# A change to a kernel

A Trainium2 kernel in raw Bass. Each change is traced through the code before it is run; then its result is given, and at the end why.

## The inputs

From the reference program:

~~~python
D_MODEL = 1024
BATCH = 1
SEQ = 256
DEPTH = 2
CONV_DIM = 512
CONV_WIDTH = 3
RET_HEADS = 4
RET_HEAD_DIM = 128
RET_DIM = RET_HEADS * RET_HEAD_DIM
GLA_HEADS = 4
GLA_KEY_HEAD_DIM = 64
GLA_VAL_HEAD_DIM = 128
GLA_KEY_DIM = GLA_HEADS * GLA_KEY_HEAD_DIM
GLA_VAL_DIM = GLA_HEADS * GLA_VAL_HEAD_DIM
GLA_GATE_RANK = 16
GLA_GATE_TAU = 16.0
N_BRANCHES = 3
CHUNK = 64
D_FF = (((8 * D_MODEL + 2) // 3 + 255) // 256) * 256
ROPE_BASE = 10000.0
EPS = 1e-6
IN_COLS = 3 * CONV_DIM + 4 * RET_DIM + 2 * GLA_KEY_DIM + 2 * GLA_VAL_DIM + GLA_GATE_RANK + N_BRANCHES * D_MODEL
GRID_W = 64
CTX_LEN = 256
CONV_K = 31
MLSTM_HEADS = 4
MLSTM_DIM = 1024
MLSTM_HEAD_DIM = MLSTM_DIM // MLSTM_HEADS
MLSTM_CHUNK = 64
M_INIT = -1e30
ATTN_HEADS = 8
ATTN_KV_HEADS = 2
ATTN_GROUP = ATTN_HEADS // ATTN_KV_HEADS
ATTN_HEAD_DIM = 64
ATTN_DIM = ATTN_HEADS * ATTN_HEAD_DIM
KV_DIM = ATTN_KV_HEADS * ATTN_HEAD_DIM
Q_BLOCK = 128
ROPE_THETA = 10000.0
D_FF_2 = 2816
FFN_CONV_K = 3
N_BRANCH = 3
def setup_inputs(seed=0):
    out = dict(first_inputs(seed))
    for name, value in second_inputs(seed + 1).items():
        if name != "x":
            out[name + "_2"] = value
    return out
def setup_inputs(seed=0):
    import zlib
    import numpy as np
    out = dict(_drawn_inputs(seed))
    spreads = {}
    factors = {'ada_b_2': 4.141,
     'norm1_w_2': 8.0,
     'norm2_w_2': 8.0,
     'branch_gate_b_2': 8.0,
     'conv_dw_b_2': 8.0,
     'conv_ln_w_2': 8.0,
     'conv_ln_b_2': 8.0,
     'mlstm_norm_w_2': 8.0,
     'q_norm_w_2': 8.0,
     'k_norm_w_2': 8.0,
     'ffn_conv_b_2': 8.0}
    for name, (base, spread) in spreads.items():
        noise = np.random.default_rng([zlib.crc32(name.encode()), seed]).standard_normal(out[name].shape)
        drawn = base * np.exp(spread * noise) if base else spread * noise
        out[name] = jnp.asarray(drawn.astype(out[name].dtype))
    for name, factor in factors.items():
        out[name] = (out[name] * factor).astype(out[name].dtype)
    return out
~~~

## The kernel

This version passes the check below. Parts that the changes do not touch are left out, as marked.

~~~python
import numpy as np
import concourse.bass as bass
from concourse import mybir
from concourse.alu_op_type import AluOpType as ALU
F32 = mybir.dt.float32
F32R = mybir.dt.float32r
I32 = mybir.dt.int32
ACT = mybir.ActivationFunctionType
AX_X = mybir.AxisListType.X
P = 128
D = 1024
KD = D // P
SEQ = 256
T2 = 2 * SEQ
X_PIECES = 4
CTX, LAT = (0, SEQ), (SEQ, T2)
DEPTH = 2
# ... lines 18 to 24 left out
NFF = FF // P
FF_HALF = NFF // 2
# ... lines 27 to 29 left out
AH, AKV, AD = 8, 2, 64
AG = AH // AKV
# ... lines 32 to 35 left out
UNIT = 8
RAW, SPLIT = 3, 4
W_SLOTS = 4
MODS = 6
ADA_LAYER = MODS * KD
ADA_UNITS = DEPTH * ADA_LAYER
ADA_SLOTS = 6
# ... lines 43 to 58 left out
    for place, n in enumerate(spread(KD, FFNS[3:NFF - 3])):
# ... lines 60 to 63 left out
    at, n = [], ADA_FROM[l]
# ... lines 65 to 70 left out
for _l in range(DEPTH):
    _free = 0
    for _place, _units in enumerate(ADA_AT[_l]):
        for _u in _units:
            if _u % KD == KD - 1 and _place < POST2:
                _next = [p for p in GATES + FFNS if p > _place and p >= _free]
                ROWS_AT[_l, _next[0]] = TURN_AT[_l, _next[1]] = MOD_AT[_l, _next[2]] = _u // KD
# ... lines 78 to 96 stand in the diff
        self.k = len(rows)
        self.wide = len(cols) // P
def span(start, n=P):
# ... lines 100 to 141 left out
        for step, i in mixer2(l):
# ... lines 143 to 163 left out
        for half in range(2):
# ... lines 165 to 240 left out
TILES = stream_tiles()
N_BLOCKS = sum(t.k * t.wide for t in TILES)
N_UNITS = N_BLOCKS // UNIT
assert N_BLOCKS % UNIT == 0
def pack_weights(inputs):
# ... lines 246 to 258 left out
    for t in TILES:
        w = inputs[t.array][t.layer]
        if t.array == "w_attn_out_2":
            order = [r for j in range(AG) for r in span(j * AD, AD) + span((j + AG) * AD, AD)]
# ... lines 263 to 270 left out
    at, out = 0, {}
# ... lines 272 to 305 left out
    for key, (at, n) in VEC.items():
# ... lines 307 to 316 left out
        elif name in ("q_norm_w_2", "k_norm_w_2"):
# ... lines 318 to 330 left out
    def at(name):
        return c[:, CONST[name][0]:CONST[name][0] + CONST[name][1]]
# ... lines 333 to 356 left out
    half = RD // 2
# ... lines 358 to 369 left out
class Expect:
    def __init__(self, engine):
        self.engine, self.seen = engine, {}
    def need(self, sem, more=1):
        self.seen[sem.name] = self.seen.get(sem.name, 0) + more
        self.engine.wait_ge(sem, self.seen[sem.name])
    def later(self, sem, more):
        self.seen[sem.name] = self.seen.get(sem.name, 0) + more
        return self.seen[sem.name]
class Chain:
    def __init__(self, engine, sem):
        self.engine, self.sem, self.n = engine, sem, 0
    def do(self, instruction):
        instruction.then_inc(self.sem, 1)
        self.n += 1
        return self.n
    def settle(self, n=None):
# ... lines 387 to 393 stand in the diff
class Place:
    def __init__(self):
        self.first_out, self.first_block, self.outs = [], [], []
        self.bank, self.before, last_out = [], [], {}
# ... lines 398 to 434 left out
PLACE = Place()
FFN2_AT = [next(i for i, t in enumerate(TILES) if t.name == "fa" and t.layer == l) for l in range(DEPTH)]
def load_order():
# ... lines 438 to 441 left out
    def unit_after(i):
        return (PLACE.first_block[i] + TILES[i].k * TILES[i].wide - 1) // UNIT - 1
    order = [(n - RAW - SPLIT, 0, n) for n in range(N_UNITS)]
    for l in range(DEPTH):
        def at(place):
            if place in GATES:
                return unit_after(tile_of[l, "branch"][place])
            if place < FFNS[0]:
                return unit_after(tile_of[l, "out"][KD - 1])
            if place in FFNS:
                return unit_after(tile_of[l, "ffu"][place - FFNS[0]])
            return unit_after(tile_of[l, "ffd"][KD - 1])
# ... lines 454 to 467 stand in the diff
    names = set()
    class Region:
# ... lines 470 to 492 left out
    silu_c = sbuf.put("silu_c", [P, KD, 2])
    eps = sbuf.put("eps", [P, 1])
    raw = sbuf.put("raw", [P, RAW, UNIT * P])
    w_hi = sbuf.put("w_hi", [P, SPLIT, UNIT * P], F32R)
    w_lo = sbuf.put("w_lo", [P, SPLIT, UNIT * P], F32R)
    xs = sbuf.put("xs", [P, KD, T2])
    at_h_hi = sbuf.at
    at_h_lo = at_h_hi + 4 * KD * T2
    hl = sbuf.put("hl", [P, 2, KD, T2], F32R)
# ... lines 502 to 507 left out
    work = R0.view().put("work", [P, KD, T2])
# ... lines 509 to 602 left out
    late_acc = e.put("late_acc", [P, 2, 2, T2])
    late_turned = e.put("late_turned", [P, 2, 2, T2])
# ... lines 605 to 613 left out
    hid2 = r.put("hid2", [P, 2, FF_HALF, T2], F32R)
# ... lines 615 to 619 left out
    ident, ones = c_("ident"), c_("ones")
# ... lines 621 to 632 left out
    banks = [nc.alloc_psum_tensor(f"bank{i}", [P, T2], F32) for i in range(8)]
    STAT, X = banks[2], banks[3:8]
    root_col, inv_col = sd[:, T2 - 8:T2 - 4], sd[:, T2 - 4:T2]
    token_bank = [X[0], X[1], X[3], X[4]]
    head_bank = [STAT, X[4]]
    o_rows = [X[4][:, 0:P], STAT[:, 0:P]]
    def change_row(k):
# ... lines 640 to 645 stand in the diff
    def sem(name):
        return nc.alloc_semaphore(name)
    raw_loaded = [sem(f"raw_loaded{i}") for i in range(RAW)]
    ada_loaded = [sem(f"ada_loaded{i}") for i in range(ADA_SLOTS)]
    late_loaded = [sem(f"late_loaded{i}") for i in range(LATE_SLOTS)]
    late_used, late_summed, late_folded, late_ready = [
        sem(n) for n in ("late_used", "late_summed", "late_folded", "late_ready")]
# ... lines 653 to 659 left out
    tile_done = sem("tile_done")
    tile_out = sem("tile_out")
    x_loaded = [sem(f"x_loaded{i}") for i in range(X_PIECES)]
    ctx_loaded, norm_loaded, vec_loaded, ones_loaded, cst_loaded, tables_loaded, stored = [
        sem(n) for n in ("ctx_loaded", "norm_loaded", "vec_loaded", "ones_loaded", "cst_loaded", "tables_loaded", "stored")]
    trig_args, trig_done = [
        sem(n) for n in ("trig_args", "trig_done")]
    eps_ready, half_ready, silu_c_ready = [
# ... lines 668 to 673 stand in the diff
        sem(n) for n in ("sq_ready", "stat_ready", "std_ready", "inv_ready", "inv_spread")]
    norm_rows, hi_done, h_ready = [
        sem(n) for n in ("norm_rows", "hi_done", "h_ready")]
    raw_hi, raw_ready = [
        sem(n) for n in ("raw_hi", "raw_ready")]
    rot_done, rot_used, qk_ready = [
        sem(n) for n in ("rot_done", "rot_used", "qk_ready")]
    score_done, ret_a_ready, ret_o_done, ret_o_out = [
        sem(n) for n in ("score_done", "ret_a_ready", "ret_o_done", "ret_o_out")]
    logit_done, logit_out, logit_ln = [
        sem(n) for n in ("logit_done", "logit_out", "logit_ln")]
    lev_diff, lev_exp, lev_rows, lev_done, lev_taken = [
        sem(n) for n in ("lev_diff", "lev_exp", "lev_rows", "lev_done", "lev_taken")]
    gla_o_done, gla_o_out = [
        sem(n) for n in ("gla_o_done", "gla_o_out")]
    conv_used = sem("conv_used")
    mean_done, centred = [
        sem(n) for n in ("mean_done", "centred")]
    y_rows, y_hi_done, y_ready = [
        sem(n) for n in ("y_rows", "y_hi_done", "y_ready")]
    merge_used, sum_ready, gate1_ready, ffg_ready = [
        sem(n) for n in ("merge_used", "sum_ready", "gate1_ready", "ffg_ready")]
    merged_rows, merged_hi, merged_ready = [
        sem(n) for n in ("merged_rows", "merged_hi", "merged_ready")]
    ff_rows, ff_hi, ff_ready = [
        sem(n) for n in ("ff_rows", "ff_hi", "ff_ready")]
    cin_used, cy_ready, ln_rows = [
        sem(n) for n in ("cin_used", "cy_ready", "ln_rows")]
    aq_scaled, aq_rot, aq_ready = [
        sem(n) for n in ("aq_scaled", "aq_rot", "aq_ready")]
    av_turned, av_out = [
        sem(n) for n in ("av_turned", "av_out")]
    a_score, a_neg, a_exp, a_prob = [
        sem(n) for n in ("a_score", "a_neg", "a_exp", "a_prob")]
    a_turned, a_pt, a_o_done, a_o_hi, a_o_out = [
        sem(n) for n in ("a_turned", "a_pt", "a_o_done", "a_o_hi", "a_o_out")]
    mg_turned, pre_ready, lsg_ln, lsg_ready = [
        sem(n) for n in ("mg_turned", "pre_ready", "lsg_ln", "lsg_ready")]
    fsum_done, gcol_ready, rows_turned, rows_ready, mx_split = [
        sem(n) for n in ("fsum_done", "gcol_ready", "rows_turned", "rows_ready", "mx_split")]
    m_score, m_score_out, mx_done = [
        sem(n) for n in ("m_score", "m_score_out", "mx_done")]
    w_arg, w_exp, w_ready, m_acc = [
        sem(n) for n in ("w_arg", "w_exp", "w_ready", "m_acc")]
    em_in, em_out, m_taken = [
        sem(n) for n in ("em_in", "em_out", "m_taken")]
    head_root, head_scaled, head_turned, head_lows = [
        sem(n) for n in ("head_root", "head_scaled", "head_turned", "head_low")]
    merge2_used = sem("merge2_used")
    fc_mid, fc_rows, fc_gate = [
        sem(n) for n in ("fc_mid", "fc_rows", "fc_gate")]
    ff2_rows, ff2_hi, ff2_ready = [
        sem(n) for n in ("ff2_rows", "ff2_hi", "ff2_ready")]
    dve_chain, act_chain = [
        sem(n) for n in ("dve_chain", "act_chain")]
# ... lines 729 to 743 left out
    with nc.Block() as block:
        @block.sync
        def _(sp):
# ... lines 747 to 797 left out
        def _(pool):
# ... lines 799 to 812 left out
        def _(pe):
            E = Expect(pe)
            at = {"tile": 0, "unit": -1, "stat": 0, "rows": 0}
            def wait_unit(u):
                if u > at["unit"]:
                    pe.wait_ge(lo_ready, u + 1)
                    at["unit"] = u
# ... lines 820 to 823 left out
            def product(x, c0, c1, count=1, fresh=None, late=None, more=1):
                for i_tile in range(count):
                    t, n, b = TILES[at["tile"]], PLACE.first_out[at["tile"]], PLACE.first_block[at["tile"]]
                    acc = bank_of(n)[:, c0:c1]
                    for k in range(t.k):
                        wait_unit((b + k) // UNIT)
                        slot, i = (b + k) // UNIT % SPLIT, (b + k) % UNIT
                        wh, wl = w_hi[:, slot, i * P:(i + 1) * P], w_lo[:, slot, i * P:(i + 1) * P]
# ... lines 832 to 838 left out
                        if k == t.k - 1:
                            last.then_inc(tile_done, 1)
# ... lines 841 to 843 left out
            def product_halves(x, c0, c1, count=1, fresh=None, more=1):
                for i_tile in range(count):
                    t, n, b = TILES[at["tile"]], PLACE.first_out[at["tile"]], PLACE.first_block[at["tile"]]
                    acc = bank_of(n)
                    def high(k):
# ... lines 849 to 854 left out
                    while k0 < t.k:
                        wait_unit((b + k0) // UNIT)
# ... lines 857 to 865 left out
                        if k1 == t.k:
                            last.then_inc(tile_done, 1)
                        elif (b + k1) % UNIT == 0:
                            last.then_inc(unit_used, 1)
                        k0 = k1
                    at["tile"] += 1
# ... lines 872 to 888 stand in the diff
                            last = nc.tensor.matmul(acc[:, :], wh, x[:, :, k, c0:c1], start=k == 0, stop=k == KD - 1)
                            if k == 0:
                                last = nc.tensor.matmul(acc[:, 0:SEQ], wl, x[:, 0, k, c0:c1], start=False, stop=False)
                        else:
                            nc.tensor.matmul(acc[:, c0:c1], wh, x[:, 0, k, c0:c1], start=k == 0, stop=False)
                            nc.tensor.matmul(acc[:, c0:c1], wh, x[:, 1, k, c0:c1], start=False, stop=False)
                            last = nc.tensor.matmul(acc[:, c0:c1], wl, x[:, 0, k, c0:c1], start=False, stop=k == KD - 1)
                        if k == KD - 1:
                            last.then_inc(tile_done, 1)
                at["tile"] += count
            def values(first, count=1):
                for _ in range(count):
                    t, n, b = TILES[at["tile"]], PLACE.first_out[at["tile"]], PLACE.first_block[at["tile"]]
                    for i in range(PLACE.outs[at["tile"]]):
                        acc = bank_of(n + i)[:, 0:2 * P]
                        c = first + i * P
                        for k in range(t.k):
                            u, j = (b + 2 * k) // UNIT, (b + 2 * k) % UNIT
                            wait_unit(u)
                            wh, wl = w_hi[:, u % SPLIT, j * P:(j + 2) * P], w_lo[:, u % SPLIT, j * P:(j + 2) * P]
# ... lines 909 to 911 left out
                        last.then_inc(tile_done, 1)
                    at["tile"] += 1
            def row_sum(i, n, row, c0, c1, weights=ones):
# ... lines 915 to 920 left out
                if i == n - 1:
                    last.then_inc(stat_ready, 1)
            def token_sums(bank, row, c0, c1, first, last):
                for j in range(c0 // P, c1 // P):
                    done = nc.tensor.matmul(bank[:, j * P:(j + 1) * P], row[:, j * P:(j + 1) * P], ones,
                                            start=first and j == c0 // P, stop=last, skip_group_check=True)
                return done
            def stat_free():
                if at["stat"]:
                    E.need(std_ready)
                at["stat"] += 1
            def spread_inverse(bank, c0, c1):
                E.need(inv_ready)
                for j in range(c0 // P, c1 // P):
# ... lines 935 to 940 stand in the diff
                token_sums(STAT, work[:, 0, :], c0, c1, True, False)
                for k in range(KD - single, KD):
                    E.need(sq_tile, 1 if k > KD - single else KD - single + 1)
                    last = token_sums(STAT, work[:, k, :], c0, c1, False, k == KD - 1)
                last.then_inc(stat_ready, 1)
                spread_inverse(STAT, c0, c1)
            def row_squares(rows, c0, c1):
# ... lines 948 to 950 left out
                if k == KD - 1:
                    last.then_inc(stat_ready, 1)
            def raw_rows(x, c0, c1, count):
                first = at["tile"]
                accs = [bank_of(PLACE.first_out[first + i]) for i in range(count)]
                for k in range(KD):
                    E.need(raw_ready)
                    for i, acc in enumerate(accs):
                        u = PLACE.first_block[first + i] // UNIT
                        wait_unit(u)
                        wh, wl = w_hi[:, u % SPLIT, k * P:(k + 1) * P], w_lo[:, u % SPLIT, k * P:(k + 1) * P]
# ... lines 962 to 964 left out
                        if k == KD - 1:
                            last.then_inc(tile_done, 1)
                    row_squares([k], SEQ, T2)
                at["tile"] += count
            def norm_sums(c0, c1, bank, units=(), spread_bank=None, spare=0):
# ... lines 970 to 978 left out
                last.then_inc(stat_ready, 1)
                spread_inverse(spread_bank or bank, c0, c1)
            def projected(x, l, c0, fresh, next_norm, more=1, half=None):
                if l == DEPTH - 1:
                    first = 2 if fresh is merged_ready else 0
                    if first:
                        side_by_side(x, c0, T2, first, fresh, halves=True)
                    product_halves(x, c0, T2, KD - 1 - first, fresh=None if first else fresh, more=more)
                    product(x, c0, T2)
                elif half is None:
                    product(x, c0, T2, KD, fresh=fresh, more=more)
                else:
# ... lines 991 to 998 stand in the diff
                pe.wait_ge(ada_loaded[slot], 16 * (unit // ADA_SLOTS + 1))
                if unit == 0:
# ... lines 1001 to 1020 left out
            def fold_late(half, step):
                if (half, step) in LATE_FOLD_AT:
                    part = LATE_FOLD_AT[half, step]
                    pe.wait_ge(late_summed, part + 1)
                    if part:
                        pe.wait_ge(late_ready, part)
                    first = 0 if part < 2 else 1
                    acc = STAT[:, 0:2 * KD].rearrange("p (s c) -> p s c", s=2)
                    for j in range(4):
                        last = nc.tensor.matmul(acc[32 * j:32 * j + 32, first:, :], c_("fold"),
                                                late_rows[:, first:, :, j], start=True, stop=True)
# ... lines 1032 to 1034 left out
            for l in range(DEPTH):
# ... lines 1036 to 1053 left out
                outs = {}
# ... lines 1055 to 1158 left out
                if l == DEPTH - 1:
                    pe.wait_ge(ctx_square_sum, 1)
                    nc.tensor.matmul(STAT[:, 0:SEQ], ones, work[:, 0, 0:SEQ], start=True, stop=True).then_inc(ctx_sum, 1)
# ... lines 1162 to 1166 left out
            for l in range(DEPTH):
                c0 = 0 if l < DEPTH - 1 else SEQ
                cols = slice(c0, T2)
                if l == 0:
                    norm_sums(SEQ, T2, X[4], spread_bank=STAT, spare=4)
                    pe.wait_ge(ctx_ready, KD)
                pairs, before = att_pairs(l), att_before(l)
# ... lines 1174 to 1180 stand in the diff
                        product(hl, c0, T2, 2)
                    elif step in ("q", "gate"):
                        product(hl, c0, T2)
# ... lines 1184 to 1205 left out
                    elif step == "vturn":
                        pe.wait_ge(tile_out, outs["v", 0])
# ... lines 1208 to 1210 left out
                    elif step == "gturn":
                        pe.wait_ge(tile_out, outs["mg", 0])
# ... lines 1213 to 1308 left out
                    elif step == "acc":
                        h, d, n = i
                        n_head = l * MH + h
                        if n == 0 and d == 0:
                            pe.wait_ge(tile_out, outs["mv", h])
# ... lines 1314 to 1333 left out
                    elif step == "hout":
# ... lines 1335 to 1337 left out
                        for j in range(2):
                            for q in range(c0 // P, 4):
                                last = nc.tensor.transpose(head_bank[j][:, q * P:(q + 1) * P],
# ... lines 1341 to 1360 stand in the diff
            E = Expect(act)
            C = Chain(act, act_chain)
            at = {"tile": 0, "unit": 0}
            def split_through(u):
                while at["unit"] <= min(u, N_UNITS - 1):
                    n = at["unit"]
                    act.wait_ge(raw_loaded[n % RAW], 16 * (n // RAW + 1))
                    if n >= SPLIT:
                        kind, count = PLACE.free[n - SPLIT]
                        act.wait_ge(tile_done if kind == "tile" else unit_used, count)
                    nc.scalar.activation(w_hi[:, n % SPLIT, :], raw[:, n % RAW, :], ACT.Copy).then_inc(hi_ready, 1)
                    at["unit"] += 1
            def next_tile():
                i = at["tile"]
                first, t = PLACE.first_block[i], TILES[i]
# ... lines 1376 to 1395 left out
            def square(k, src, c0, c1, done):
                nc.scalar.activation(work[:, k, c0:c1], src[:, k, c0:c1], ACT.Square).then_inc(done, 1)
# ... lines 1398 to 1422 left out
            def split_shifted(n, l, c0):
                for k in range(KD):
                    for i in range(c0 // SEQ, 2):
                        E.need(norm_rows)
                        part = slice(i * SEQ, (i + 1) * SEQ)
                        nc.scalar.activation(h_hi[:, k, part], work[:, k, part], ACT.Identity,
                                             bias=mod[:, l, 3 * n * KD + k, i:i + 1]).then_inc(hi_done, 1)
            def square_rows(with_ctx=False):
# ... lines 1431 to 1437 left out
                for f in range(KD - 1):
# ... lines 1439 to 1446 left out
                    if with_ctx and 1 <= f <= KD // 2:
                        act.wait_ge(mod_ready, MODS)
# ... lines 1449 to 1455 left out
                nc.scalar.activation(work[:, KD - 1, c0:c1], last, ACT.Square).then_inc(sq_tile, 1)
# ... lines 1457 to 1462 left out
            def square_update(c0, c1, next_norm):
                if next_norm:
                    nc.scalar.preload_act_table(ACT.Sqrt)
                outs = []
                for f in range(KD + 1):
# ... lines 1468 to 1474 stand in the diff
            E.need(eps_ready)
            c0, c1 = LAT
            def raw_high(k, l):
                nc.scalar.activation(y1_hi[:, k, :], xs[:, k, SEQ:T2], ACT.Copy, scale=v_("norm_mix_pre", l, k))\
                    .then_inc(raw_hi, 1)
            def split_rows(c0, c1, units):
                for k in range(KD):
# ... lines 1482 to 1484 left out
                    nc.scalar.activation(h_hi[:, k, c0:c1], norm_row(k), ACT.Copy).then_inc(hi_done, 1)
            for l in range(DEPTH):
                first = PLACE.first_block[at["tile"]] // UNIT
# ... lines 1488 to 1514 left out
                def square_heads(o, i):
                    nc.scalar.activation(o_sq[:, i, :], o[:, 2 * i:2 * i + 2, :], ACT.Square).then_inc(sq_ready, 1)
# ... lines 1517 to 1634 left out
            for l in range(DEPTH):
# ... lines 1636 to 1643 left out
                for step, i in mixer2(l):
# ... lines 1645 to 1702 left out
                    elif step == "att":
# ... lines 1704 to 1717 left out
                        if 2 <= i < len(pairs) + 2:
                            n = before + i - 2
                            q, j, _ = pairs[i - 2]
# ... lines 1721 to 1770 left out
                    elif step == "row":
                        if i == 0:
                            act.wait_ge(tile_done, outs["gate", (2, KD - 1)])
# ... lines 1774 to 1780 stand in the diff
                    n0 = NFF * l + FF_HALF * half
                    gate_rows2 = []
                    for t in range(FF_HALF + 2):
                        if t < FF_HALF:
# ... lines 1785 to 1800 left out
                            nc.scalar.activation(gate_rows2[t - 1], fc[:, (t - 1) % 2, 1, cols], ACT.Silu)\
                                .then_inc(fc_gate, 1)
                        if t >= 2:
# ... lines 1804 to 1810 stand in the diff
            C = Chain(dve, dve_chain)
            V = nc.vector
            MUL, ADD, SUB = ALU.mult, ALU.add, ALU.subtract
# ... lines 1814 to 1817 left out
            def token_inverses(c0, c1):
                E.need(std_ready)
                cols = slice(c0 // P, c1 // P)
                V.reciprocal(inv_col[:, cols], root_col[:, cols]).then_inc(inv_ready, 1)
                E.need(inv_spread)
            def norm1(name, l):
                c0, c1 = LAT
                token_inverses(c0, c1)
                for k in range(KD + 2):
                    if k < KD:
                        V.scalar_tensor_tensor(work[:, k, c0:c1], xs[:, k, c0:c1], v_(name, l, k), X[4][:, c0:c1],
                                               MUL, MUL).then_inc(norm_rows, 1)
                    if k >= 2:
                        E.need(hi_done)
                        V.tensor_tensor(h_lo[:, k - 2, c0:c1], work[:, k - 2, c0:c1], h_hi[:, k - 2, c0:c1], SUB)\
                            .then_inc(h_ready, 1)
            def add_square(k, c0, c1, single=SINGLE1):
                E.need(sq_tile)
                if k > 1:
                    C.settle(added[0])
                if k:
                    total = work[:, 0, c0:c1] if k == 1 else STAT[:, c0:c1]
                    dst = STAT[:, c0:c1] if k < KD - 1 - single else work[:, 0, c0:c1]
                    last = V.tensor_tensor(dst, total, work[:, k, c0:c1], ADD)
                    if k < KD - 1 - single:
                        added[0] = C.do(last)
                    else:
                        last.then_inc(sq_ready, 1)
# ... lines 1846 to 1848 left out
            def add_halves(dst):
                n = E.later(tile_out, 1) - 1
                dve.wait_ge(tile_done, n + 1)
                V.reduce_sum(dst, both_halves(banks[PLACE.bank[n]]), AX_X).then_inc(tile_out, 1)
# ... lines 1853 to 1928 left out
            def add_normed(name, l):
# ... lines 1930 to 1945 left out
                if name == "norm_ffn_post" and l < DEPTH - 1:
                    for k in range(KD + 1):
# ... lines 1948 to 1952 left out
                        if k < KD:
                            C.settle()
                            V.tensor_tensor(xs[:, k, c0:c1], change_row(k), xs[:, k, c0:c1], ADD).then_inc(x_ready, 1)
# ... lines 1956 to 1994 left out
            def add_modulation(part):
                l, i = part // MODS, part % MODS * KD
                dve.wait_ge(ada_turned, part + 1)
                turned = X[4][:, 0:2 * P].rearrange("p (c j r) -> p j c r", c=2, j=4)[:, :, :, 0:2]
# ... lines 1999 to 2032 stand in the diff
            def add_late(half, step):
                if (half, step) in LATE_ADD_AT:
                    part = LATE_ADD_AT[half, step]
                    first, i = 0 if part < 2 else 1, part * KD
                    dve.wait_ge(late_folded, part + 1)
                    folded = STAT[:, 0:2 * KD].rearrange("p (s c) -> p c s", s=2)[:, :, first:]
                    bias = v_("ada_b_2", DEPTH - 1, i, KD).unsqueeze(2).to_broadcast([P, KD, 2 - first])
                    V.tensor_tensor(mod[:, DEPTH - 1, i:i + KD, first:], folded, bias, ADD).then_inc(late_ready, 1)
# ... lines 2041 to 2048 stand in the diff
                if (l, place) in ROWS_AT:
                    take_modulation(ROWS_AT[l, place])
# ... lines 2051 to 2057 left out
            for l in range(DEPTH):
# ... lines 2059 to 2064 left out
                outs = {}
# ... lines 2066 to 2246 left out
            dve.wait_ge(mod_ready, MODS)
            def norm2(n, l, c0):
                token_inverses(c0, T2)
                streams = [(i, slice(i * SEQ, (i + 1) * SEQ)) for i in range(c0 // SEQ, 2)]
# ... lines 2251 to 2258 stand in the diff
                            last = V.scalar_tensor_tensor(h_lo[:, k - 1, part], work[:, k - 1, part],
                                                          mod[:, l, 3 * n * KD + k - 1, i:i + 1], h_hi[:, k - 1, part],
                                                          ADD, SUB)
                        last.then_inc(h_ready, 1)
            def add_gated(part_of_mod, l, c0, first_tile, next_norm, half=None):
# ... lines 2264 to 2269 stand in the diff
                        if l == DEPTH - 1 and f == KD - 1:
                            acc = slice(SEQ, T2)
                        stream = i if l < DEPTH - 1 else 1
                        part = slice(stream * SEQ, (stream + 1) * SEQ)
                        last = V.scalar_tensor_tensor(xs[:, f, part], banks[PLACE.bank[n]][:, acc],
                                                      mod[:, l, part_of_mod * KD + f, stream:stream + 1], xs[:, f, part], MUL, ADD)
# ... lines 2276 to 2290 stand in the diff
            dve.wait_ge(ctx_loaded, 16)
            dve.wait_ge(x_ready, 2 * KD * DEPTH)
            tapped = {}
            for l in range(DEPTH):
                c0 = 0 if l < DEPTH - 1 else SEQ
                cols = slice(c0, T2)
                first, ns = c0 // SEQ, 2 - c0 // SEQ
                if l:
                    dve.wait_ge(late_ready, MODS)
# ... lines 2300 to 2308 left out
                outs = {}
                COUNT = {"c": 2, "q": 1, "k": 1, "v": 1, "mg": 1, "mq": 2, "mk": 2, "mv": 4, "mo": 2, "gate": 1, "branch": 1}
                for step, i in mixer2(l):
                    if step in COUNT:
                        outs[step, i] = E.later(tile_out, COUNT[step])
                    elif step == "glu":
                        for j in range(2):
                            dve.wait_ge(tile_out, outs["c", i + j])
                            V.scalar_tensor_tensor(z2[:, j, first:2, PAD:PAD + SEQ], by_stream(cin[:, j, 1, cols]), 1.0,
                                                   by_stream(cin[:, j, 0, cols]), ADD, MUL).then_inc(cin_used, 1)
# ... lines 2319 to 2596 left out
~~~

## The check

Each version is built for the chip and then run in the instruction-level simulator with its race detector on. The run must end, and the outputs must be finite and agree with the reference within bounds. A version can fail by a data race, a semaphore race, a deadlock, NaN or inf, wrong values, a read of memory that it has not written, or a refusal by the build. The simulator fills memory that was never written with NaN and refuses most reads of bytes that still belong to an earlier tile.

## Change 1, to the kernel above

~~~diff
--- before.py
+++ after.py
@@ -78,19 +78,30 @@
                 _free = _next[2]
                 assert (_next[1] in GATES) == (_next[2] in GATES)
 LATE_SLOTS = 4
-LATE_AT, LATE_FOLD_AT, LATE_ADD_AT = {}, {}, {}
+LATE_AT, LATE_TURN_AT, LATE_SUM_AT, LATE_FOLD_AT, LATE_ADD_AT, LATE_LAST = {}, {}, {}, {}, {}, {}
+LATE_FOLDS_BEHIND = 3
+def late_streams(part):
+    return range(0 if part < 2 else 1, 2)
 def late_places():
-    places = [(0, t, 0) for t in range(1, FF_HALF)]
-    places += [(0, FF_HALF + f, 0) for f in range(KD) for _ in range(2)]
-    places += [(1, t, j) for t in range(FF_HALF) for j in range(2)]
-    assert len(places) == ADA_LAYER
-    for n, place in enumerate(places):
-        LATE_AT.setdefault(place, []).append(n)
-    for part, (fold, add) in enumerate((((0, 9), (0, 10)), ((0, FF_HALF + 4), (0, FF_HALF + 5)), ((1, 0), (1, 1)),
-                                        ((1, 4), (1, 5)), ((1, 8), (1, 9)), ((1, FF_HALF + 1), (1, FF_HALF + 2)))):
-        assert places[KD * part + KD - 1][:2] < fold < add
-        LATE_FOLD_AT[fold], LATE_ADD_AT[add] = part, part
+    places = iter([(0, t, j) for t in range(FF_HALF) for j in range(2)]
+                  + [(0, FF_HALF + f, j) for f in range(KD) for j in range(3)]
+                  + [(1, t, j) for t in range(FF_HALF) for j in range(2)] + [(1, FF_HALF, 0)])
+    steps = [(half, step) for half in range(2) for step in range(FF_HALF + KD)]
+    for part in range(MODS):
+        for k in range(KD):
+            for i in late_streams(part):
+                place = next(places)
+                LATE_AT.setdefault(place, []).append((KD * part + k, i))
+                if part and k == 0 and i == late_streams(part)[0]:
+                    LATE_SUM_AT[place] = part - 1
+            LATE_LAST[KD * part + k] = place
+        LATE_TURN_AT[place if part >= 2 else next(places)] = part
+    LATE_SUM_AT[next(places)] = MODS - 1
+    for (half, step, _), part in LATE_SUM_AT.items():
+        fold = steps.index((half, step)) + LATE_FOLDS_BEHIND
+        LATE_FOLD_AT[steps[fold]], LATE_ADD_AT[steps[fold + 1]] = part, part
 late_places()
+LATE_END = max(step - FF_HALF for half, step in LATE_ADD_AT if half)
 class Tile:
     def __init__(self, name, array, layer, rows, cols):
         self.name, self.array, self.layer, self.rows, self.cols = name, array, layer, rows, cols
@@ -387,7 +398,8 @@
         self.engine.wait_ge(self.sem, self.n if n is None else n)
 FEW, MANY, WITH_STAT, THREE = [0, 1], [0, 1, 3, 4, 5, 6, 7], [0, 1, 2], [0, 1, 3]
 SUM_A, SUMS_G = 4, [5, 6, 7]
-SINGLE1, SINGLE2 = 1, 3
+SINGLE1, SINGLES2 = 1, (1, 3)
+HI_BEFORE2 = 4 * KD
 MIX_RAW_BANKS = 0, 1, 3, 5
 MIX_RAW_LAST = [t for t in TILES if t.name in ("gq", "gk") and t.layer == DEPTH - 1]
 MIX_RAW = 5
@@ -454,14 +466,14 @@
         used = [at(place) + (j if place in GATES + FFNS else 0)
                 for place, units in enumerate(ADA_AT[l]) for j, _ in enumerate(units)]
         for i in range(ADA_FROM[l + 1] - ADA_FROM[l]):
-            first = at(4) if i % ADA_SLOTS == ADA_SLOTS - 1 else at(0)
+            first = at(max(4, i + 1) if i % ADA_SLOTS == ADA_SLOTS - 1 else i)
             order.append((used[i - ADA_SLOTS] if i >= ADA_SLOTS else first, 1, ADA_FROM[l] + i))
     def late_tile(half, step):
         first = FFN2_AT[0] + half * (2 * FF_HALF + KD)
         return first + (2 * step if step < FF_HALF else FF_HALF + step)
-    late_used = [unit_after(late_tile(half, step) + 1 + j) for (half, step, j), units in LATE_AT.items() for _ in units]
+    late_used = [unit_after(late_tile(half, step) + 1 + j) for half, step, j in (LATE_LAST[n] for n in range(ADA_LAYER))]
     for i in range(ADA_LAYER):
-        order.append((late_used[i - LATE_SLOTS] if i >= LATE_SLOTS else unit_after(FFN2_AT[0] - 3), 2, i))
+        order.append((late_used[i - LATE_SLOTS] if i >= LATE_SLOTS else unit_after(FFN2_AT[0] - 3) + i, 2, i))
     return [(kind, n) for _, kind, n in sorted(order)]
 LOADS = load_order()
 def mixer_stack_kernel(nc, stream, vectors, consts, decay, gla_masks, positions, x_in, ctx_in, out):
@@ -640,6 +652,10 @@
         return banks[MIX_RAW_BANKS[3]][:, k % 2 * SEQ:(k % 2 + 1) * SEQ]
     def norm_row(k):
         return X[k % 2][:, k // 2 % 2 * SEQ:(k // 2 % 2 + 1) * SEQ]
+    def stream_bank(l, n, i):
+        if i == 0:
+            return STAT
+        return banks[PLACE.bank[PLACE.first_out[FFN2_AT[l] + 3]]] if n else X[4]
     def ctx_row(k):
         return X[k % 4][:, 0:SEQ]
     half_sum = STAT[:, 0:SEQ]
@@ -668,6 +684,7 @@
         sem(n) for n in ("eps_ready", "half_ready", "silu_c_ready")]
     x_ready = sem("x_ready")
     sq_tile = sem("sq_tile")
+    last_ctx_row = sem("last_ctx_row")
     ctx_squares, ctx_square_sum, ctx_sum, ctx_root, ctx_rows, ctx_hi, ctx_ready = [
         sem(n) for n in ("ctx_squares", "ctx_square_sum", "ctx_sum", "ctx_root", "ctx_rows", "ctx_hi", "ctx_ready")]
     sq_ready, stat_ready, std_ready, inv_ready, inv_spread = [
@@ -872,17 +889,30 @@
             def keep_busy(acc, count):
                 for _ in range(count):
                     nc.tensor.matmul(acc[:, 0:2 * P], ident, cst[:, 0:2 * P], start=True, stop=True)
-            def side_by_side(x, c0, c1, count, fresh, halves=False, spare=0):
+            def side_by_side(x, c0, c1, count, fresh, halves=False, spare=0, high=None):
                 first = at["tile"]
                 assert all(PLACE.first_block[first + i] % UNIT == 0 and TILES[first + i].k == KD for i in range(count))
                 accs = [bank_of(PLACE.first_out[first + i]) for i in range(count)]
                 keep_busy(accs[0], spare)
                 for k in range(KD):
+                    if high:
+                        pe.wait_ge(hi_done, high[0] + high[1] * (k + 1))
+                        for i, acc in enumerate(accs):
+                            u = PLACE.first_block[first + i] // UNIT
+                            wait_unit(u)
+                            wh, wl = w_hi[:, u % SPLIT, k * P:(k + 1) * P], w_lo[:, u % SPLIT, k * P:(k + 1) * P]
+                            nc.tensor.matmul(acc[:, c0:c1], wh, x[:, 0, k, c0:c1], start=k == 0, stop=False)
+                            nc.tensor.matmul(acc[:, c0:c1], wl, x[:, 0, k, c0:c1], start=False, stop=False)
                     E.need(fresh)
                     for i, acc in enumerate(accs):
                         u = PLACE.first_block[first + i] // UNIT
                         wait_unit(u)
                         wh, wl = w_hi[:, u % SPLIT, k * P:(k + 1) * P], w_lo[:, u % SPLIT, k * P:(k + 1) * P]
+                        if high:
+                            last = nc.tensor.matmul(acc[:, c0:c1], wh, x[:, 1, k, c0:c1], start=False, stop=k == KD - 1)
+                            if k == KD - 1:
+                                last.then_inc(tile_done, 1)
+                            continue
                         if halves:
                             if k:
                                 nc.tensor.matmul(acc[:, 0:SEQ], wl, x[:, 0, k, c0:c1], start=False, stop=False)
@@ -935,6 +965,22 @@
                     last = nc.tensor.matmul(bank[:, j * P:(j + 1) * P], inv_col[:, j:j + 1].to_broadcast([P, P]), ident,
                                             start=True, stop=True)
                 last.then_inc(inv_spread, 1)
+            def spread_streams(l, n):
+                E.need(inv_ready)
+                for i, part in enumerate((CTX, LAT)):
+                    for j in range(part[0] // P, part[1] // P):
+                        last = nc.tensor.matmul(stream_bank(l, n, i)[:, j * P:(j + 1) * P],
+                                                inv_col[:, j:j + 1].to_broadcast([P, P]), ident, start=True, stop=True)
+                    last.then_inc(inv_spread, 1)
+            def both_streams_sum(l, n):
+                E.need(sq_ready)
+                stat_free()
+                token_sums(STAT, work[:, 0, :], 0, T2, True, False)
+                for i, part in enumerate((CTX, LAT)):
+                    E.need(sq_tile, 1 if i else KD)
+                    last = token_sums(STAT, work[:, KD - 1, :], *part, False, True)
+                last.then_inc(stat_ready, 1)
+                spread_streams(l, n)
             def last_rows_sum(c0, c1, single):
                 E.need(sq_ready)
                 stat_free()
@@ -991,8 +1037,10 @@
                     for f in range(KD):
                         product(x, c0, T2, fresh=None if f else fresh, more=more)
                         fold_late(half, FF_HALF + f)
-                if next_norm:
-                    last_rows_sum(c0, T2, SINGLE2)
+                if next_norm and c0 == 0:
+                    both_streams_sum(*next_norm)
+                elif next_norm:
+                    last_rows_sum(c0, T2, SINGLES2[l])
             def modulation_unit(unit):
                 part, k, slot = unit // KD, unit % KD, unit % ADA_SLOTS
                 acc = X[1 + part % 3]
@@ -1174,7 +1222,8 @@
                 outs = {}
                 for step, i in mixer2(l):
                     if (step, i) == ("c", 0):
-                        side_by_side(hl, c0, T2, 3, h_ready, spare=5 if l else 3)
+                        side_by_side(hl, c0, T2, 3, h_ready, spare=2,
+                                     high=(HI_BEFORE2 + 3 * KD, 2) if l else (HI_BEFORE2, 1))
                     elif (step, i) == ("c", 1):
                         product(hl, c0, T2)
                     elif step in ("c", "mq", "mo"):
@@ -1341,20 +1390,21 @@
                                                            hacc[:, q, j * P:(j + 1) * P], ident)
                             last.then_inc(head_turned, 1)
                     outs[step, i] = PLACE.first_out[at["tile"]]
-                projected(hl, l, c0, merged_ready, True)
+                projected(hl, l, c0, merged_ready, (l, 1))
                 for half in range(2):
                     E.seen[tile_out.name] = PLACE.first_out[at["tile"]]
                     together = 0 if half else 3
                     if together:
                         side_by_side(hl, c0, T2, together, h_ready, halves=l == DEPTH - 1,
-                                     spare=3 if l == DEPTH - 1 else 5)
+                                     spare=3 if l == DEPTH - 1 else 2,
+                                     high=None if l == DEPTH - 1 else (HI_BEFORE2 + KD, 2))
                     if l == DEPTH - 1:
                         product_halves(hl, c0, T2, 2 * FF_HALF - together)
                     else:
                         for t in range(FF_HALF):
                             product(hl, c0, T2, 2 * (t + 1) - max(together, 2 * t) if 2 * (t + 1) > together else 0)
                             fold_late(half, t)
-                    projected(hid2, l, c0, tile_out if l < DEPTH - 1 else ff2_ready, half == 1 and l < DEPTH - 1,
+                    projected(hid2, l, c0, tile_out if l < DEPTH - 1 else ff2_ready, (l + 1, 0) if half == 1 and l < DEPTH - 1 else None,
                               2 if l < DEPTH - 1 else 1, None if l == DEPTH - 1 else half)
         @block.scalar
         def _(act):
@@ -1468,7 +1518,12 @@
                     if f < KD:
                         outs.append(next_tile())
                         E.later(tile_done, 1)
-                    if next_norm and f:
+                    if next_norm and f == KD and c0 == 0:
+                        act.wait_ge(last_ctx_row, next_norm)
+                        square(f - 1, xs, *CTX, sq_tile)
+                        act.wait_ge(tile_out, outs[f - 1] + 1)
+                        square(f - 1, xs, *LAT, sq_tile)
+                    elif next_norm and f:
                         act.wait_ge(tile_out, outs[f - 1] + 1)
                         square(f - 1, xs, c0, c1, sq_tile)
             nc.scalar.preload_act_table(ACT.Sqrt)
@@ -1774,7 +1829,7 @@
                         E.need(merged_rows)
                         nc.scalar.activation(h_hi[:, i, cols], mix[:, i, cols], ACT.Copy).then_inc(merged_hi, 1)
                     outs[step, i] = E.seen.get(tile_done.name, 0)
-                square_update(c0, T2, True)
+                square_update(c0, T2, 1)
                 token_roots(STAT, c0, T2)
                 split_shifted(1, l, c0)
                 for half in range(2):
@@ -1804,7 +1859,7 @@
                             E.need(ff2_rows)
                             nc.scalar.activation(hid2_hi[:, t - 2, cols], gate_rows2[t - 2], ACT.Copy)\
                                 .then_inc(ff2_hi, 1)
-                    square_update(c0, T2, half == 1 and l < DEPTH - 1)
+                    square_update(c0, T2, 2 if half == 1 and l < DEPTH - 1 else 0)
         @block.vector
         def _(dve):
             E = Expect(dve)
@@ -1999,34 +2054,37 @@
                 bias = v_("ada_b_2", l, i, KD).rearrange("p (j c) -> p j c", c=2).unsqueeze(3).to_broadcast([P, 4, 2, 2])
                 V.tensor_tensor(mod[:, l, i:i + KD, :].rearrange("p (j c) s -> p j c s", c=2), turned, bias, ADD)\
                     .then_inc(mod_ready, 1)
-            late_chain = [0, 0]
-            def late_unit(n):
+            late_chain, late_turns = [0, 0], [0, 0]
+            def late_row(n, i):
                 part, k = n // KD, n % KD
                 raw_unit = late_raw[n % LATE_SLOTS]
                 dve.wait_ge(late_loaded[n % LATE_SLOTS], 16 * (n // LATE_SLOTS + 1))
-                for i in range(0 if part < 2 else 1, 2):
-                    if k == 0:
-                        last = V.tensor_scalar(late_acc[:, i, :, :], raw_unit, silu_c[:, k, i:i + 1], None, MUL)
+                if k == 0:
+                    if part:
+                        C.settle(late_turns[i])
+                    last = V.tensor_scalar(late_acc[:, i, :, :], raw_unit, silu_c[:, k, i:i + 1], None, MUL)
+                else:
+                    if i:
+                        dve.wait_ge(late_used, n)
                     else:
-                        if i:
-                            dve.wait_ge(late_used, n)
-                        else:
-                            C.settle(late_chain[i])
-                        last = V.scalar_tensor_tensor(late_acc[:, i, :, :], raw_unit, silu_c[:, k, i:i + 1],
-                                                      late_acc[:, i, :, :], MUL, ADD)
-                    if i == 0:
-                        late_chain[i] = C.do(last)
-                last.then_inc(late_used, 1)
-                if k == KD - 1:
-                    sum_late(part)
+                        C.settle(late_chain[i])
+                    last = V.scalar_tensor_tensor(late_acc[:, i, :, :], raw_unit, silu_c[:, k, i:i + 1],
+                                                  late_acc[:, i, :, :], MUL, ADD)
+                if i:
+                    last.then_inc(late_used, 1)
+                else:
+                    late_chain[i] = C.do(last)
+            def turn_late(part):
+                dve.wait_ge(late_used, KD * (part + 1))
+                if part:
+                    dve.wait_ge(late_summed, part)
+                for i in late_streams(part):
+                    late_turns[i] = C.do(V.transpose(late_turned[:, i, :, :], late_acc[:, i, :, :]))
             def sum_late(part):
-                dve.wait_ge(late_used, KD * (part + 1))
-                for i in range(0 if part < 2 else 1, 2):
-                    C.do(V.transpose(late_turned[:, i, :, :], late_acc[:, i, :, :]))
-                C.settle()
+                C.settle(late_turns[1])
                 if part:
                     dve.wait_ge(late_folded, part)
-                for i in range(0 if part < 2 else 1, 2):
+                for i in late_streams(part):
                     blocks = late_turned[:, i, :, :].rearrange("p a (b n) -> p (a b) n", n=32)
                     last = V.reduce_sum(late_rows[:, i, :, :].rearrange("p c j -> p (c j)"), blocks, AX_X)
                 last.then_inc(late_summed, 1)
@@ -2041,8 +2099,12 @@
             def late_at(half, step, j=0):
                 if j == 0:
                     add_late(half, step)
-                for n in LATE_AT.get((half, step, j), ()):
-                    late_unit(n)
+                if (half, step, j) in LATE_SUM_AT:
+                    sum_late(LATE_SUM_AT[half, step, j])
+                for n, i in LATE_AT.get((half, step, j), ()):
+                    late_row(n, i)
+                if (half, step, j) in LATE_TURN_AT:
+                    turn_late(LATE_TURN_AT[half, step, j])
             def modulation_at(l, place):
                 if (l, place) in MOD_AT:
                     add_modulation(MOD_AT[l, place])
@@ -2251,8 +2313,11 @@
                 for k in range(KD + 1):
                     if k < KD:
                         for i, part in streams:
+                            if k == 0 and c0 == 0 and i:
+                                E.need(inv_spread)
+                            inverse = STAT if c0 else stream_bank(l, n, i)
                             V.scalar_tensor_tensor(work[:, k, part], xs[:, k, part], gain[:, n, k, i:i + 1],
-                                                   STAT[:, part], MUL, MUL).then_inc(norm_rows, 1)
+                                                   inverse[:, part], MUL, MUL).then_inc(norm_rows, 1)
                     if k:
                         for i, part in streams:
                             E.need(hi_done)
@@ -2264,6 +2329,9 @@
                 for f in range(KD):
                     n = PLACE.first_out[first_tile + f]
                     E.later(tile_out, 1)
+                    if next_norm and c0 == 0 and f and (half is None or f > LATE_END):
+                        for k in range(0 if half is not None and f == LATE_END + 1 else f - 1, f):
+                            add_square(k, c0, T2, SINGLES2[l])
                     dve.wait_ge(tile_done, n + 1)
                     for i in range(1 if l == DEPTH - 1 and f == KD - 1 else 2):
                         acc = slice(i * SEQ, (i + 1) * SEQ)
@@ -2276,15 +2344,18 @@
                         if l == DEPTH - 1 and i == 0 and f < KD - 1:
                             C.do(last)
                             C.settle()
+                        if next_norm and c0 == 0 and i == 0 and f == KD - 1:
+                            last.then_inc(last_ctx_row, 1)
                     last.then_inc(tile_out, 1)
                     if half is not None:
-                        late_at(half, FF_HALF + f)
-                        if (half, f) == (1, 3):
+                        for j in range(1 if half else 3):
+                            late_at(half, FF_HALF + f, j)
+                        if (half, f) == (1, LATE_END):
                             dve.wait_ge(late_ready, MODS)
-                    if next_norm and 2 <= f < KD - SINGLE2 + 2:
-                        add_square(f - 2, c0, T2, SINGLE2)
+                    if next_norm and c0 and 2 <= f < KD - SINGLES2[l] + 2:
+                        add_square(f - 2, c0, T2, SINGLES2[l])
                 if next_norm:
-                    E.later(sq_tile, SINGLE2)
+                    E.later(sq_tile, SINGLES2[l] if c0 else 2)
                 dve.wait_ge(tile_out, n + 1)
             dve.wait_ge(half_ready, 1)
             dve.wait_ge(silu_c_ready, 1)
~~~

### Trace

1. Hunks in order.
 - `late_places`: LATE_AT rebuilt, new schedule dicts LATE_TURN_AT, LATE_SUM_AT, LATE_LAST, and the step number LATE_END.
 - Constants: `SINGLES2 = (1, 3)`, `HI_BEFORE2 = 32`.
 - `load_order`: keys of ADA and late loads on the sync queue.
 - `stream_bank`: STAT for the context; X[4] or the bank of tile FFN2_AT+3 for the latents. `last_ctx_row`: new semaphore.
 - `side_by_side`: `high` argument on hi_done.
 - PE: `spread_streams`, `both_streams_sum`; `projected` takes a tuple.
 - ACT: `square_update` splits the last row by stream.
 - DVE: `late_row`, `turn_late`, `sum_late`, `late_at`, `norm2`, `add_gated`.

2. Late places by hand. KD=8, FF_HALF=11. The iterator holds 22+24+22+1=69.
 - Part 0 takes 0..15, turn at 16. Part 1 takes 17..32 (sum 0 at 17), turn at 33.
 - Parts 2 to 5 take 34..41, 42..49, 50..57, 58..65, each turned at its last place, with sums 1 to 4 at 34, 42, 50, 58. Sum 5 is at 66. No StopIteration.
 - As steps: sum 0 (0,8,1), sum 1 (0,15,0), sum 2 (0,17,2), sum 3 (1,2,0), sum 4 (1,6,0), sum 5 (1,10,0).
 - Folds: (0,11), (0,18), (1,1), (1,5), (1,9), (1,13). Adds: (0,12), (1,0), (1,2), (1,6), (1,10), (1,14). LATE_END=14-11=3.
 - `range(1 if half else 3)` visits every down-step place used. The up loop that calls `late_at(half, t, j)` is left out; the old table already used j=0,1 there.

3. Is each accumulator ordered? `late_used` is incremented only by i=1, so before row n, k>0, `wait_ge(late_used, n)` covers rows 0..n-1. Row i=0 settles `late_chain[0]`. At k=0 of parts 1 and later, `C.settle(late_turns[i])` covers the transpose that read late_acc. `turn_late` waits late_used 8(part+1) and late_summed part, so late_turned is free. `sum_late` settles the later transpose. A slot is released by the i=1 row, issued after the i=0 row on the strict-FIFO Vector queue. These close.

4. Does a wait form a cycle? The tightest is sum 2 at (0,17,2): `wait_ge(late_folded, 2)` needs fold 1 at (0,18), after PE's tile f=7.
 - DVE has already evacuated f=6 (`tile_out` precedes `late_at`), so even two banks let PE run f=7. That fold needs late_summed 2 (sum 1, earlier) and late_ready 1 (the add at (0,12), earlier). PE proceeds.
 - Weights: the first late load blocked on a row at or after that place is load 28 (row 24). Its key is unit_after(tile 31), so raw units up to seven past that key are already queued, and tile 29's weights lie before it. No cycle.
 - Down rows: load i comes after the unit before the last of tile s+1+j. For j=2 that is tile s+3, consumed, where two more down steps follow, at (s+2, j=0) or later; DVE has then evacuated s+2, so PE can run s+3. Closed for these rows.

5. ADA keys: at(0)..at(4), and for i=5 `max(4, 6)` gives at(6) instead of at(4). ADA_AT is left out, so whether unit 5 is consumed before place 6 is not visible. The first four late loads move only later, by i units, up to the tile before FFN2; row 0 at (0,0,0) still follows.

6. The square count for c0=0. ACT issues squares 0..6 whole, then row 7 CTX and row 7 LAT: nine increments. PE needs `KD` then 1: nine. DVE runs `add_square(0..6)`, seven, plus `E.later(sq_tile, 2)`: nine. With SINGLES2[0]=1, k=1..5 write STAT and k=6 writes work[:,0] and increments sq_ready. In half 1, f=4 runs k=0..3, then 4, 5, 6. For c0=SEQ: five plus three is eight, and PE takes 6+1+1. All agree.

7. Can DVE waiting for square f-1 before tile f lock up? ACT issues `next_tile()` for f, then waits tile_out of f-1, which DVE has already sent. The splitting needs units four back, hence tiles that PE can finish with f-1 evacuated. The last trip: `last_ctx_row` rises on the i=0 instruction at f=7, to 1 after the merge and 2 after FFN half 1, matching arguments 1 and 2. That instruction carries no other increment, since l=0.

8. STAT in half 1. Part 5 folds at (1,13); DVE adds at (1,14) and waits `late_ready, MODS` at f=3. The first STAT write by `add_square` is at f=4. No PE fold follows, so bank sharing is ordered. At (0,11) fold 0 lies behind PE's h_ready waits, which follow norm2's reads of STAT.

9. `both_streams_sum`: the first token_sums has start only at j=0, and the later ones accumulate. The Trainium skill's PSUM page says first_mm clears the whole bank's bits over the written quadrants, so j=1..3 overwrite and the row-7 sums add. Right values. STAT's last DVE read is before sq_ready.

10. `spread_streams`: inv_ready follows std_ready, stat_ready, the LAT square of row 7 and hence the last tile_out, so DVE's earlier tile reads are done before X[4] or the other bank is written. inv_spread rises twice; DVE takes one in `token_inverses` and one at k=0, i=1. While PE fills the second bank, DVE reads STAT: a different bank, as the PSUM page requires. PE passes (0,1) and (1,0), and norm2 picks the same banks for the same l and n.

11. Can PE overwrite a stream bank while DVE still reads it? Tile FFN2_AT+3 is only written after `side_by_side` has taken all eight h_ready; h_ready for k=7 follows the norm rows of k=7. The three accs must differ from it and from X[4]; PLACE's assignment is left out. Consecutive outputs in MANY differ, and THREE has no bank 7. No collision is visible.

12. hi_done. Stage two at l=0 gives 8 (latents only; context through ctx_ready, awaited earlier). n=1 at l=0 gives 16, and l=1 n=0 gives 16. Bases 32, 40 and 56 match `HI_BEFORE2`, `+KD`, `+3*KD`, with steps 1, 2, 2 in CTX, LAT order. The base 32 is four times KD; the calls behind it are left out, though two norms in each of two layers fit it.
 High products: start at k=0 only, wh and wl on hi, then wh on lo with stop at k=7: the same three terms as the old branch. h_lo is read after `E.need(fresh)`.

13. Operands: each new Vector instruction has at most one PSUM input (STAT or the stream bank, with xs or work in SBUF). work rows are rewritten by norm2 only after std_ready, hence after PE read them. Legal.

14. Weighing: every count closes in printed lines. Open are PLACE's banks, ADA_AT and the 32 of HI_BEFORE2. The riskiest new access is DVE's read of the second stream bank beside PE's early high products; `E.need(inv_spread)` opens it and `E.need(fresh)` before tile 3 closes the one at n=1. The forecast is a pass, with a PSUM race or a load-order deadlock as the remaining risk.

Verdict before the run: it passes the check (chance of passing: 77 in 100).

### Result

The version passed the check.

## Why change 1 passed

A near version failed with a data race:

~~~text
RaceCondition: Single-core race (core 0)
WRITE(late_acc_129) without proper synchronization with prior op WRITE(late_acc_129) which is DVE instruction #1676, but this WRITE is only synchronized with DVE instructions through #1675.
[cut]
~~~

From that version to this one:

~~~diff
--- before.py
+++ after.py
@@ -85,5 +85,5 @@
 def late_places():
     places = iter([(0, t, j) for t in range(FF_HALF) for j in range(2)]
-                  + [(0, FF_HALF + f, 0) for f in range(KD) for _ in range(3)]
+                  + [(0, FF_HALF + f, j) for f in range(KD) for j in range(3)]
                   + [(1, t, j) for t in range(FF_HALF) for j in range(2)] + [(1, FF_HALF, 0)])
     steps = [(half, step) for half in range(2) for step in range(FF_HALF + KD)]
@@ -2349,5 +2349,6 @@
                     last.then_inc(tile_out, 1)
                     if half is not None:
-                        late_at(half, FF_HALF + f)
+                        for j in range(1 if half else 3):
+                            late_at(half, FF_HALF + f, j)
                         if (half, f) == (1, LATE_END):
                             dve.wait_ge(late_ready, MODS)
~~~

The easiest place to break is the handover of `late_acc` between parts at down step f = 6. `late_at` runs, inside one place, the sum, then all rows, then the turn. So the last row and turn of part 2 must lie at an earlier place than the sum of part 2 and the first row of part 3. `for f in range(KD) for j in range(3)` does this. Items 40, 41 and 42 are (0,17,0), (0,17,1) and (0,17,2): `turn_late(2)` runs at j = 1, `sum_late(2)` and row 24 at j = 2, and `for j in range(1 if half else 3)` visits them in that order.

The near version used `(0, FF_HALF + f, 0)` three times, so all three items were (0,17,0). Sum 2 then ran first, next rows 22, 23 and 24, and only afterwards the turn. Row 24's `C.settle(late_turns[i])` still held part 1's transpose. Nothing made its write wait for row 23, whose own `late_used` wait reached row 22 only. Likely these are the pair named: prior write #1676, synchronized through #1675.

The rule comes from the code and the message: from part 1 on, the `k == 0` overwrite waits for earlier uses of `late_acc` only through `late_turns`, so the previous turn must have been issued.

The trace in hindsight. The forecast was right. Steps 2 and 3 decided it: step 2 places sum 2 at (0,17,2) and the turn one place earlier, and step 3 rests the overwrite on `C.settle(late_turns[i])`. Neither tests the order of sum, rows and turn inside `late_at`, on which the near version fell, and step 14 ranks another access as riskiest.

Recounted: 69 places, the folds and adds, nine squares for both streams, eight for the latents, bases 32, 40 and 56.

Steps 5, 11 and 12 rested on left-out lines: ADA_AT, PLACE's banks and the calls behind the base 32. The pass settles those three doubts for the simulator; no chip run is shown.

To carry over. When work is rescheduled through a table keyed by place, check whether two stages of one buffer's handover share a key, and in what order the dispatcher runs the stages within that key. A wait on a recorded count protects only if the recording call has already been issued.
